# A change to a kernel

A Trainium2 kernel in raw Bass for eight cores. Each change is traced through the code before it is run; then its result is given, and at the end why.

## The inputs

From the reference program:

~~~python
D_MODEL = 1024
BATCH = 16
SEQ = 256
DEPTH = 1
DEC_BATCH = 2
DEC_SEQ = 1024
PAST_LEN = 256
GRID_W = 64
HEAD_DIM = 64
H_A = 8
H_B = 8
KV_B = 2
G_B = H_B // KV_B
W_A = H_A * HEAD_DIM
W_B = H_B * HEAD_DIM
KV_W_B = KV_B * HEAD_DIM
MIX_WIDTH = W_A + W_B
IN_WIDTH = 3 * W_A + W_B + 2 * KV_W_B
NA_ROWS = 8
NA_COLS = 16
SWA_WINDOW = 128
BLOCK = 128
D_FF = 2816
ROPE_THETA = 10000.0
EPS = 1e-6
NEG_INF = -1e30
def setup_inputs(seed: int = 0) -> dict:
    key = jax.random.key(seed)
    ks = jax.random.split(key, 24)
    nrm = lambda k, shape, s: jax.random.normal(k, shape, jnp.float32) * s
    gain = lambda k, shape: 1.0 + 0.01 * jax.random.normal(k, shape, jnp.float32)
    return {
        'x_prompt': nrm(ks[0], (BATCH, SEQ, D_MODEL), 1.0),
        'x_sample': nrm(ks[1], (DEC_BATCH, DEC_SEQ, D_MODEL), 1.0),
        'cache_a_k': nrm(ks[2], (DEC_BATCH, DEPTH, PAST_LEN, H_A, HEAD_DIM), 1.0),
        'cache_a_v': nrm(ks[3], (DEC_BATCH, DEPTH, PAST_LEN, H_A, HEAD_DIM), 1.0),
        'cache_b_k': nrm(ks[4], (DEC_BATCH, DEPTH, PAST_LEN, KV_B, HEAD_DIM), 1.0),
        'cache_b_v': nrm(ks[5], (DEC_BATCH, DEPTH, PAST_LEN, KV_B, HEAD_DIM), 1.0),
        'c': nrm(ks[6], (DEC_BATCH, D_MODEL), 1.0),
        'c_ctx': nrm(ks[7], (D_MODEL,), 1.0),
        'w_mod': nrm(ks[8], (DEPTH, D_MODEL, 6 * D_MODEL), 0.5 * D_MODEL ** -0.5),
        'b_mod': nrm(ks[9], (DEPTH, 6 * D_MODEL), 0.01),
        'g_mix_pre': gain(ks[10], (DEPTH, D_MODEL)),
        'g_mix_post': gain(ks[11], (DEPTH, D_MODEL)),
        'g_ffn_pre': gain(ks[12], (DEPTH, D_MODEL)),
        'g_ffn_post': gain(ks[13], (DEPTH, D_MODEL)),
        'w_in': nrm(ks[14], (DEPTH, D_MODEL, IN_WIDTH), D_MODEL ** -0.5),
        'rpb_a': nrm(ks[15], (DEPTH, H_A, 2 * NA_ROWS - 1, 2 * NA_COLS - 1), 0.1),
        'sink_b': nrm(ks[16], (DEPTH, KV_B, G_B), 0.5),
        'g_grp_a': gain(ks[17], (DEPTH, W_A)),
        'g_grp_b': gain(ks[18], (DEPTH, W_B)),
        'w_out': nrm(ks[19], (DEPTH, MIX_WIDTH, D_MODEL), MIX_WIDTH ** -0.5),
        'w_up': nrm(ks[20], (DEPTH, D_MODEL, 2 * D_FF), D_MODEL ** -0.5),
        'conv_w': nrm(ks[21], (DEPTH, 3, 2 * D_FF), 3 ** -0.5),
        'conv_b': nrm(ks[22], (DEPTH, 2 * D_FF), 0.01),
        'w_down': nrm(ks[23], (DEPTH, D_FF, D_MODEL), D_FF ** -0.5),
    }
~~~

## The kernel

This version passes the check below. Parts that the changes do not touch are left out, as marked.

~~~python
import numpy as np
import concourse.bass as bass
import concourse.mybir as mybir
from concourse.bass_utils import run_bass_kernel_spmd
F32 = mybir.dt.float32
BF16 = mybir.dt.bfloat16
AF = mybir.ActivationFunctionType
ALU = mybir.AluOpType
EPS = 1e-6
NEG = -30000.0
D = 1024
NW = 768
NO = 258
NKB = 514
DFF = 2816
NPAIR = 22
NWU = 14
NH2 = 772
HBW = 1161
SWW = 774
IN_SPECS = [
    ("xp", [512, D]), ("xw", [NW, D]), ("xh", [2, D]),
# ... lines 23 to 29 left out
OUT_SPECS = [
# ... lines 31 to 34 left out
class Sem:
    def __init__(self, nc, name, plan):
        self.h = nc.alloc_semaphore(name)
        self.name = name
        self.plan = plan
        self.n = 0
    def tick(self, key, n=1):
        self.n += n
        self.plan[(self.name, key)] = self.n
        return n
    def at(self, key):
        return self.plan[(self.name, key)] if self.plan["full"] else self.plan.get((self.name, key), 1)
class Eng:
    def __init__(self, e):
        self.e = e
        self.seen = {}
    def wait_ge(self, sem, key):
        v = sem.at(key)
        if self.seen.get(sem.name, 0) < v:
            self.e.wait_ge(sem.h, v)
            self.seen[sem.name] = v
class Arena:
    def __init__(self, nc, lo, hi):
        self.nc, self.pos, self.hi = nc, lo, hi
    def take(self, name, shape, dtype, align=32):
        size = int(np.prod(shape[1:])) * mybir.dt.size(dtype)
        t = self.nc.alloc_sbuf_tensor_at(name, list(shape), dtype, offset=self.pos)
        self.pos += (size + align - 1) // align * align
        assert self.pos <= self.hi, (name, self.pos, self.hi)
        return t
def h2col(t):
    return 128 * t + t // 2 + (1 if t >= 4 else 0)
PAIRS_O = [4, 5, 6, 7, 0, 1, 2, 3]
UNITS_O = [(i, part) for i in PAIRS_O for part in (("c0", "c1", "b1", "b2") if i >= 4 else ("c0", "c1", "u1", "u2", "u3"))]
NUP = 16
def oa_segs(part):
    return {
        "c0": (258, [("C", 0, 0, 258, 0)]),
        "c1": (258, [("C", 1, 0, 258, 0)]),
        "u1": (452, [("W", 0, 0, 129, 0), ("W", 1, 0, 257, 129), ("W", 5, 193, 258, 386), ("W", 5, 0, 1, 451)]),
        "u2": (451, [("W", 2, 0, 258, 0), ("W", 4, 65, 258, 258)]),
        "u3": (258, [("W", 3, 0, 258, 0)]),
        "b1": (388, [("B", 0, 0, 129, 0), ("B", 1, 0, 257, 129), ("X", 0, 0, 258, 386)]),
        "b2": (386, [("B", 2, 1, 258, 0), ("B", 3, 129, 258, 257)]),
    }[part]
def unit_of(u):
    return (u // 8, u % 8, None) if u < NUP else (2,) + UNITS_O[u - NUP]
def first_of_pair(u):
    return u < NUP or unit_of(u)[2] == "c0"
def last_of_pair(u):
    return u < NUP or unit_of(u)[2] in ("b2", "u3")
def pair_no(u):
    return u if u < NUP else NUP + PAIRS_O.index(unit_of(u)[1])
def group_no(n):
    return n // 4
def attn(lo, hi):
    out, late = [], []
    for u in range(lo, hi + 2):
        st = []
        if u < hi:
            st.append(("qk", u))
        if u - 2 >= lo:
            st.append(("pv", u - 2))
            if last_of_pair(u - 2):
                n = pair_no(u - 2)
                st.append(("fin", n))
                if n % 4 == 3:
                    late.append((len(out) + 1, ("gn", n // 4)))
        st += [x for k, x in late if k == len(out)]
        out.append(st)
    out.append([x for k, x in late if k == len(out)])
    return out
def schedule():
    s = [("ns", 0), ("ns", 1), ("tp", 0), ("ns", 2), ("tp", 1), ("ns", 3), ("tp", 2), ("tp", 3)]
    s += [("cm", 2), ("cm", 3), ("cm", 0), ("cm", 1), ("mod", 0, 0)]
    s += [("kv", t) for t in range(4)] + [("K", t) for t in range(4)]
    for c in range(4):
        s += [("qa", c), ("KT", c)]
    s += [("V", t) for t in range(4)] + [("qb", 0), ("qb", 1), ("qb", 2), ("ns", 4), ("qb", 3), ("ns", 5), ("tp", 4)]
    wp = [("kaW", c, 0) for c in range(4)] + [("kaW", c, 1) for c in range(4)] + [("qaO", c) for c in range(4)]
    wp += [("gt", 4), ("gt", 5)] + [("vaW", t) for t in range(6)]
    wp += [("qbO", c) for c in range(4)] + [("kbW", 0), ("kbW", 1), ("vbW",), ("vx",)]
    rows_in = [[("ns", 6), ("tp", 5)], [("ns", 7), ("tp", 6), ("mod", 1, 0)], [("ns", 8), ("tp", 7)], [("ns", 9), ("tp", 8)], [("tp", 9), ("mod", 1, 1)]]
    pa = attn(0, NUP)
    done = 0
    for k, st in enumerate(pa):
        s += st
        if k < len(rows_in):
            s += rows_in[k]
        if k >= 3:
            upto = (k - 2) * len(wp) // (len(pa) - 3)
            s += wp[done:upto]
            done = upto
    fill = [[("wo", 0, 0)], [("wo", 0, 1), ("cm", 6)], [("wo", 1, 0), ("ns", 10)], [("wo", 1, 1), ("cm", 7), ("t2", 0)],
            [("wo", 2, 0), ("ns", 11)], [("wo", 2, 1), ("t2", 1), ("cm", 8)], [("cm", 9), ("wo", 3, 0), ("ns", 12)],
            [("wo", 3, 1), ("t2", 2), ("mod2",)]]
    n = 0
    for st in attn(NUP, NUP + len(UNITS_O)):
        for x in st:
            s.append(x)
            if x[0] == "fin":
                s += fill[n]
                n += 1
    s += [("ns", 13), ("gt", 10), ("gt", 11), ("t2", 3), ("m2P",)]
    s += [("wo", 6, 0), ("wo", 6, 1), ("wo", 4, 0), ("wo", 4, 1), ("ns", 14), ("wo", 5, 0), ("wo", 5, 1), ("ns", 15)]
    s += [("up", 0), ("t2", 6), ("up", 1), ("ns", 16), ("t2", 4), ("up", 2), ("t2", 5), ("m2O",)]
    return s
SCHED = schedule()
UP_PP = [3, 0, 1, 2]
def bank_table():
    banks, before, owner = {}, {}, {}
    tn = pn = sn = an = 0
    for st in SCHED:
        k = st[0]
        if k in ("ns", "mod", "mod2", "m2P", "m2O", "fin"):
            continue
        if k == "cm" and st[1] < 4:
            b = (st[1] % 2,)
# ... lines 153 to 155 left out
        elif k in ("K", "kv", "qa", "V", "qb"):
            b = (4 + pn % 4,)
            pn += 1
        elif k in ("qk", "gn"):
# ... lines 160 to 166 left out
        elif k == "wo" and st[1] in (4, 5):
            b = (2 * (st[1] - 4) + st[2],)
        elif k == "t2" and st[1] >= 4:
            b = (4,) if st[1] in (6, 5) else (5,)
        elif k == "up":
            b = (2 * UP_PP[st[1]], 2 * UP_PP[st[1]] + 1)
        else:
            b = (6 + an % 2,)
            an += 1
        banks[st] = b
# ... lines 177 to 182 left out
        before[st] = prev
    return banks, before, owner
BANKS, BEFORE, LAST_OWNER = bank_table()
def evict_table():
    ev, n = {}, 0
    for st in SCHED:
        k = st[0]
        if k in ("K", "kv", "qa", "KT", "V", "qb", "tp"):
            ev[st] = "act" if n % 2 else "dve"
            n += 1
        elif k in ("qaO", "kaW", "vbW", "vx", "vaW"):
            ev[st] = "act" if n % 3 == 0 else "dve"
            n += 1
        elif k == "t2":
            ev[st] = "act" if st[1] in (1, 3, 6) else "dve"
    return ev
EV = evict_table()
ROPES = [st for st in SCHED if st[0] in ("qbO", "kbW")]
Y_OF_NORM = {10: 0, 11: 1, 12: 2, 13: 3, 14: 6, 15: 4, 16: 5}
NORM_OF_Y = {y: i for i, y in Y_OF_NORM.items()}
def emit(nc, plan):
    di = {n: nc.dram_tensor(n, list(sh), F32, kind="ExternalInput") for n, sh in IN_SPECS}
    do = {n: nc.dram_tensor(n, list(sh), F32, kind="ExternalOutput") for n, sh in OUT_SPECS}
    pp = [nc.alloc_psum_tensor("pp%d" % i, [128, 1024], F32) for i in range(4)]
    ps = [pp[i // 2].ap()[:, 512 * (i % 2):512 * (i % 2) + 512] for i in range(8)]
    psb = [pp[i // 2].ap().bitcast(BF16)[:, 1024 * (i % 2):1024 * (i % 2) + 1024] for i in range(8)]
    pe, act, dve, pool, sp = Eng(nc.tensor), Eng(nc.scalar), Eng(nc.vector), Eng(nc.gpsimd), Eng(nc.sync)
    def sem(name):
        return Sem(nc, name, plan)
    pe_tp, pe_cm, pe_pj, pe_qk, pe_pv, pe_gn, pe_wo, pe_up, pe_down = (
        sem("pe_" + x) for x in ("tp", "cm", "pj", "qk", "pv", "gn", "wo", "up", "down"))
    act_norm, act_ev, act_attn, act_y, act_ffn = (sem("act_" + x) for x in ("norm", "ev", "attn", "y", "ffn"))
    dve_norm, dve_ev, dve_attn, dve_y, dve_ffn = (sem("dve_" + x) for x in ("norm", "ev", "attn", "y", "ffn"))
    pool_cast, pool_rope, pool_sq, pool_a = (sem("pool_" + x) for x in ("cast", "rope", "sq", "a"))
    l_id, l_cst, l_rope, l_ckv, l_swm, l_wo, l_wd, l_xh = (sem("l_" + x) for x in ("id", "cst", "rope", "ckv", "swm", "wo", "wd", "xh"))
    l_xp = [sem("l_xp%d" % i) for i in range(4)]
    l_xw = [sem("l_xw%d" % i) for i in range(6)]
# ... lines 220 to 223 left out
    l_bg = [sem("l_bg%d" % i) for i in range(2)]
    l_gate = [sem("l_gate%d" % i) for i in range(2)]
# ... lines 226 to 229 left out
    identb = keep.take("identb", [128, 128], BF16)
# ... lines 231 to 235 left out
    AB = keep.take("AB", [128, 2, 2, 16], F32)
    smN = keep.take("smN", [128, 4, 4], F32)
    smY = keep.take("smY", [128, 4, 4], F32)
# ... lines 239 to 241 left out
    Gbc = keep.take("Gbc", [128, 2, D], F32)
# ... lines 243 to 253 left out
    wo = wo_.take("wo", [128, 8, D], BF16)
# ... lines 255 to 259 left out
    QT_O = q.take("QT_O", [128, 8, NO], BF16)
    KT_W = q.take("KT_W", [128, 4, NW], BF16)
    KB_W = q.take("KB_W", [128, NKB], BF16, 64)
    V_W = q.take("V_W", [128, 6, 512], BF16)
    V_B = q.take("V_B", [128, 512], BF16)
    V_X = q.take("V_X", [128, 128], BF16)
    KT_C = q.take("KT_C", [128, 5, 256], BF16)
    V_C = q.take("V_C", [128, 2, 640], BF16)
# ... lines 268 to 270 left out
    PT = [a.take("PT%d" % i, [128, 2, 512], BF16) for i in range(4)]
    k_lo = a.pos
    OT = [a.take("OT%d" % i, [128, 4, NO], F32) for i in range(2)]
    v_lo = a.pos
    OTnP = a.take("OTnP", [128, 8, 512], BF16)
    rt_lo = a.pos
    OTnO = a.take("OTnO", [128, 8, NO], BF16, 128)
    rt_hi = a.pos
    sq = a.take("sq", [128, 4, NO], BF16, 64)
# ... lines 280 to 283 left out
    ytmp = [a.take("ytmp%d" % i, [128, D], F32) for i in range(2)]
    yjunk = [a.take("yjunk%d" % i, [128, 512], BF16) for i in range(2)]
    xn_lo = a.pos
    xn = [a.take("xn%d" % i, [128, D], BF16) for i in range(2)]
# ... lines 288 to 297 left out
    bg = [bg_.take("bg0", [2, 2, 2, 512], F32)]
# ... lines 299 to 303 left out
    QT_P = p_.take("QT_P", [128, 8, 512], BF16)
    KT_P = p_.take("KT_P", [128, 5, 512], BF16)
    V_P = p_.take("V_P", [128, 4, 640], BF16)
# ... lines 307 to 311 left out
    HB = [hb_.take("HB%d" % i, [128, 2, HBW], BF16) for i in range(2)]
# ... lines 313 to 315 left out
    h2T = h2_.take("h2T", [128, 8, NH2], BF16)
    sw_ = Arena(nc, tail + 9344 + 12352, END)
    SWM = sw_.take("SWM", [128, SWW], BF16)
# ... lines 319 to 323 left out
    fytmp = [fy_.take("fytmp%d" % i, [128, D], F32) for i in range(2)]
    fyjunk = [fy_.take("fyjunk%d" % i, [128, 512], BF16) for i in range(2)]
# ... lines 326 to 329 left out
    flg = cst[:, 188:190]
# ... lines 331 to 333 left out
    def norm_rows(i):
        if i < 4:
            return xP[:, i, :], 128
        if i < 10:
            t = i - 4
            return (xO[:, t - 2, :] if t in (2, 3) else xws[t if t < 2 else t - 2][:]), 128
        return y_rows(Y_OF_NORM[i])[0:2]
    def y_rows(y):
        if y < 4:
            return xP[:, y, :], 128, 0
        if y < 6:
            return xO[:, y - 4, :], 128, 1
        return xH[0:2, :], 2, 1
    wup_v = di["w_up"].ap()
    wmod_v = di["w_mod"].ap().rearrange("(k p) n -> p k n", p=128)
    MOD_SLOT = {2: 0, 3: 1, 0: 2, 1: 3}
    def mod_slot(jc):
        return MOD_SLOT[jc] if jc < 4 else jc % 2
    def tensor_program():
        def bank_free(st):
            for p in BEFORE.get(st, []):
                k = p[0]
                if k == "cm" or k == "gt":
                    pe.wait_ge(dve_norm, p)
                elif k in ("qbO", "kbW"):
                    pe.wait_ge(dve_ev, p)
                elif k == "qk":
                    pe.wait_ge(act_attn, ("exp", p[1]))
                elif k == "gn":
                    pe.wait_ge(act_attn, ("gnln", p[1]))
                elif k == "pv":
                    if not (st[0] == "pv" and pair_no(st[1]) == pair_no(p[1])):
                        pe.wait_ge(dve_attn, ("ot", pair_no(p[1])))
                elif k == "wo":
                    pe.wait_ge(dve_y, ("yst", p[1]))
                elif EV[p] == "act":
                    pe.wait_ge(act_ev, p)
                else:
                    pe.wait_ge(dve_ev, p)
        def transposes(st, i):
            p = norm_rows(i)[1]
            pe.wait_ge(l_id, "all")
            pe.wait_ge(dve_norm, ("xn", i))
            for kc in range(8):
                ins = pe.e.transpose(out=psb[BANKS[st][0]][:, kc * 128:kc * 128 + p], in_=xn[i % 2][0:p, kc * 128:(kc + 1) * 128], identity=identb[0:p, 0:p])
            ins.then_inc(pe_tp.h, pe_tp.tick(st))
        def contract(pb, lhsT, rhs, first=None):
            for kc in range(8):
                if first is not None:
                    pe.wait_ge(first[kc], (first[8], kc))
                ins = pe.e.matmul(pb, lhsT=lhsT(kc), rhs=rhs(kc), start=(kc == 0), stop=(kc == 7))
            return ins
# ... lines 386 to 425 left out
        def condition(st):
            jc = st[1]
            pe.wait_ge(act_norm, "sT")
            pe.wait_ge(l_wm[mod_slot(jc)], jc)
            for ct in range(4):
                o = (jc % 2) * 8 + ct * 2
                for kc in range(8):
                    ins = pe.e.matmul(ps[BANKS[st][0]][:, o:o + 2], lhsT=wm[mod_slot(jc)][:, kc, ct * 128:(ct + 1) * 128], rhs=sT[:, kc, :],
                                      start=(kc == 0), stop=(kc == 7))
            ins.then_inc(pe_cm.h, pe_cm.tick(st))
        def gate(st):
            jc = st[1]
            pe.wait_ge(l_wm[mod_slot(jc)], jc)
            for kc in range(8):
                ins = pe.e.matmul(ps[BANKS[st][0]][0:2, :], lhsT=sT[:, kc, :], rhs=wm[mod_slot(jc)][:, kc, :], start=(kc == 0), stop=(kc == 7))
            ins.then_inc(pe_cm.h, pe_cm.tick(st))
# ... lines 442 to 536 left out
        def up_part(u, lo, hi):
            g, gv = u // 2, u % 2
            pu = pp[UP_PP[u % 4]]
            for kc in range(8):
                ins = pe.e.matmul(pu[:, lo:hi], lhsT=wu[g % NWU][:, kc, gv, :], rhs=h2T[:, kc, lo:hi], start=(kc == 0), stop=(kc == 7))
            return ins
        for st in SCHED:
# ... lines 544 to 580 left out
            elif k == "up":
                pe.wait_ge(dve_norm, "h2P")
                pe.wait_ge(l_wu[st[1] // 2], st[1] // 2)
                up_part(st[1], 0, 512)
        pe.wait_ge(dve_norm, "h2O")
        for u in range(2 * NPAIR):
            g, gv = u // 2, u % 2
            pe.wait_ge(l_wu[g % NWU], g)
            if u >= 4:
# ... lines 590 to 607 left out
    def y_banks(y):
        if y < 7:
            return [ps[BANKS[("wo", y, hf)][0]] for hf in range(2)]
        b = 2 * UP_PP[(y - 7) % 4]
        return [ps[b], ps[b + 1]]
    def evict(eng, st, scaled, plain):
        k = st[0]
        pb = ps[BANKS[st][0]]
        pbt = psb[BANKS[st][0]]
# ... lines 617 to 631 left out
            dst, c0 = (hT_P, 128 * i) if i < 4 else (hT_W, 128 * (i - 4))
            return plain(dst[:, :, c0:c0 + 128], pbt[:, :].rearrange("p (c n) -> p c n", c=8))
        if k == "t2":
            src = pbt[:, :].rearrange("p (c n) -> p c n", c=8)
            if st[1] == 6:
                return plain(h2T[:, :, 514:NH2:257], src[:, :, 0:2])
            c0 = h2col(st[1])
            return plain(h2T[:, :, c0:c0 + 128], src)
        if k == "qaO":
            return scaled(QT_O[:, st[1], :], pb[:, 0:NO])
        if k == "kaW":
# ... lines 643 to 645 left out
        if k == "vbW":
            return plain(V_B[:], pb[:, :])
        return plain(V_X[0:2, :], pb[0:2, 0:128])
    def scalar_program():
        def scaled(o, i):
            return act.e.activation(out=o, in_=i, func=AF.Copy, scale=0.125)
        def plain(o, i):
            return act.e.activation(out=o, in_=i, func=AF.Copy)
        def norm_stats(i):
# ... lines 655 to 660 left out
            else:
                act.wait_ge(dve_y, ("x", Y_OF_NORM[i], 1))
            if i >= 4:
                act.wait_ge(dve_norm, ("xn", i - 4))
            if i < 4:
                act.e.activation(out=junk[0:p, :], in_=rows_, func=AF.Square, accum_out=sm[:, 0:1]).then_inc(act_norm.h, act_norm.tick(("ssq", i)))
                act.wait_ge(dve_norm, "eps")
                act.wait_ge(act_norm, ("ssq", i))
            else:
                act.wait_ge(dve_norm, ("ssq", i))
            act.e.activation(out=sm[:, 1:2], in_=sm[:, 0:1], func=AF.Ln, scale=1.0 / D, bias=epsb[0:p, 0:1]).then_inc(act_norm.h, act_norm.tick(("ln", i)))
            act.wait_ge(act_norm, ("ln", i))
            act.e.activation(out=sm[:, 1:2], in_=sm[:, 1:2], func=AF.Exp, scale=-0.5).then_inc(act_norm.h, act_norm.tick(("rstd", i)))
        def post_stats(y, hf, pe_sem, junk_):
            _, p, _ = y_rows(y) if y < 7 else (None, 128, None)
            sm = smY[0:p, y % 4, :]
            act.wait_ge(pe_sem, (y, hf))
            if y >= 4:
                act.wait_ge(dve_y, ("yst", PRIOR[y]))
            act.e.activation(out=junk_[hf][0:p, :], in_=y_banks(y)[hf][0:p, :], func=AF.Square,
                             accum_out=sm[:, hf:hf + 1]).then_inc(act_y.h, act_y.tick(("ysq", y, hf)))
            if hf == 0:
                return
            act.wait_ge(dve_y, ("half", y))
            act.wait_ge(act_y, ("ysq", y, 1))
            act.e.activation(out=sm[:, 3:4], in_=sm[:, 1:2], func=AF.Ln, scale=1.0 / D, bias=sm[:, 2:3]).then_inc(act_y.h, act_y.tick(("yln", y)))
            act.wait_ge(act_y, ("yln", y))
            act.e.activation(out=sm[:, 3:4], in_=sm[:, 3:4], func=AF.Exp, scale=-0.5).then_inc(act_y.h, act_y.tick(("yrs", y)))
        act.wait_ge(l_cst, "all")
        act.e.activation(out=sT[:], in_=condT, func=AF.Silu).then_inc(act_norm.h, act_norm.tick("sT"))
        act.e.activation(out=esT[:], in_=sinkT, func=AF.Exp).then_inc(act_norm.h, act_norm.tick("es"))
        for st in SCHED:
# ... lines 693 to 710 left out
            elif k == "fin":
# ... lines 712 to 720 left out
                R = Rb[n % 2][:, 0:w]
# ... lines 722 to 731 left out
            elif k == "gn":
# ... lines 733 to 737 left out
                act.e.activation(out=rg[:, 0:w], in_=ps[BANKS[st][0]][:, 0:w], func=AF.Ln, scale=1.0 / 512,
                                 bias=epsb[:, 0:1]).then_inc(act_attn.h, act_attn.tick(("gnln", g)))
                act.wait_ge(act_attn, ("gnln", g))
                act.e.activation(out=rg[:, 0:w], in_=rg[:, 0:w], func=AF.Exp, scale=-0.5).then_inc(act_attn.h, act_attn.tick(("rg", g)))
            elif k == "wo":
                post_stats(st[1], st[2], pe_wo, yjunk)
        for g in range(NPAIR):
            for gv in range(2):
                u, ch = 2 * g + gv, g + NPAIR * gv
# ... lines 747 to 751 left out
            act.wait_ge(dve_ffn, ("taps", 2 * g))
            act.e.activation(out=ta[g % 2][0][:], in_=ta[g % 2][0][:], func=AF.Silu).then_inc(act_ffn.h, act_ffn.tick(("silu", g)))
        for d in range(6):
            for hf in range(2):
                post_stats(7 + d, hf, pe_down, fyjunk)
    PRIOR = {4: 0, 5: 1, 6: 2, 7: 3, 8: 4, 9: 5, 10: 6, 11: 7, 12: 8}
    def vector_program():
        def scaled(o, i):
            return dve.e.tensor_scalar_mul(out=o, in0=i, scalar1=0.125)
        def plain(o, i):
            return dve.e.tensor_copy(out=o, in_=i)
        def norm_scale(i):
            rows_, p = norm_rows(i)
            if i >= 10:
                dve.wait_ge(pool_rope, "end")
                dve.wait_ge(dve_y, ("x", Y_OF_NORM[i], 1))
            if not (i < 4):
                if i < 10:
                    dve.wait_ge(l_xw[i - 4], "in")
                if i >= 4:
# ... lines 772 to 777 left out
            dve.e.tensor_scalar_mul(out=xn[i % 2][0:p, :], in0=rows_, scalar1=smN[0:p, i % 4, 1:2]).then_inc(dve_norm.h, dve_norm.tick(("xn", i)))
        def modulate(dst, w, kc, rr):
            return dve.e.tensor_scalar(out=dst, in0=dst, scalar1=AB[:, w, 0, 2 * kc + rr:2 * kc + rr + 1],
                                       scalar2=AB[:, w, 1, 2 * kc + rr:2 * kc + rr + 1], op0=ALU.mult, op1=ALU.add)
        def scales(w):
            dve.wait_ge(dve_norm, ("cm", 6 * w + 3))
            dve.e.scalar_tensor_tensor(out=AB[:, w, 0, :], in0=AB[:, w, 0, :], scalar=1.0, in1=gcol[:, w, :],
                                       op0=ALU.add, op1=ALU.mult).then_inc(dve_norm.h, dve_norm.tick("AB%d" % w))
        def post_norm(y, hf, yt):
            rows_, p, rr = y_rows(y) if y < 7 else (y_rows(y - 7)[0], 128, 0 if y < 11 else 1)
            which = 0 if y < 7 else 1
            sm = smY[0:p, y % 4, :]
            if hf == 0:
                dve.wait_ge(act_y, ("ysq", y, 0))
                dve.e.tensor_scalar(out=sm[:, 2:3], in0=sm[:, 0:1], scalar1=1.0 / D, scalar2=EPS, op0=ALU.mult,
                                    op1=ALU.add).then_inc(dve_y.h, dve_y.tick(("half", y)))
                return
            dve.wait_ge(l_gate[which], "all")
            if y == 6:
                dve.wait_ge(l_xh, "in")
            dve.wait_ge(act_y, ("yrs", y))
            banks = y_banks(y)
            for h in range(2):
                sl = slice(h * 512, (h + 1) * 512)
                ins = dve.e.scalar_tensor_tensor(out=yt[0:p, sl], in0=banks[h][0:p, :], scalar=sm[:, 3:4], in1=Gbc[0:p, rr, sl],
                                                 op0=ALU.mult, op1=ALU.mult)
                ins.then_inc(dve_y.h, dve_y.tick(("yst", y) if h else ("yst0", y)))
            for h in range(2):
                sl = slice(h * 512, (h + 1) * 512)
                dve.wait_ge(dve_y, ("yst", y) if h else ("yst0", y))
                dve.e.tensor_tensor(out=rows_[:, sl], in0=rows_[:, sl], in1=yt[0:p, sl], op=ALU.add).then_inc(dve_y.h, dve_y.tick(("x", y, h)))
        dve.e.memset(ones64[:], 1.0)
        dve.e.memset(onesb[:], 1.0)
        dve.e.memset(V_X[:], 0.0)
        dve.e.memset(epsb[:], EPS).then_inc(dve_norm.h, dve_norm.tick("eps"))
        for st in SCHED:
# ... lines 814 to 830 left out
            elif k == "mod":
# ... lines 832 to 838 left out
                else:
                    g = st[2]
                    for t in range(4 + 3 * g, 7 + 3 * g):
                        dve.wait_ge(act_ev if EV[("tp", t)] == "act" else dve_ev, ("tp", t))
                    for kc in range(8):
                        modulate(hT_W[:, kc, 384 * g:384 * g + 384], 0, kc, 1).then_inc(dve_norm.h, dve_norm.tick(("hW%d" % g, kc)))
            elif k == "gt":
                jc = st[1]
                w, hf = jc // 6, jc % 2
                dve.wait_ge(l_bg[w], "all")
                dve.wait_ge(pe_cm, st)
                dve.e.tensor_tensor(out=bg[w][:, hf, 0, :], in0=ps[BANKS[st][0]][0:2, :], in1=bg[w][:, hf, 0, :],
# ... lines 851 to 896 left out
                                                     op0=ALU.mult, op1=ALU.mult)
                ins.then_inc(dve_attn.h, dve_attn.tick(("otn", g)))
            elif k == "wo":
                post_norm(st[1], st[2], ytmp[st[1] % 2])
            elif k == "m2P":
                dve.wait_ge(dve_norm, "AB1")
                dve.wait_ge(dve_norm, ("cm", 7))
                for t in range(4):
                    dve.wait_ge(act_ev if EV[("t2", t)] == "act" else dve_ev, ("t2", t))
                dve.e.memset(h2T[:, :, 256:514:257], 0.0)
                for kc in range(8):
                    ins = modulate(h2T[:, kc, 0:514].rearrange("p (s n) -> p s n", s=2)[:, :, 0:256], 1, kc, 0)
                ins.then_inc(dve_norm.h, dve_norm.tick("h2P"))
            elif k == "m2O":
                for t in (4, 5, 6):
                    dve.wait_ge(act_ev if EV[("t2", t)] == "act" else dve_ev, ("t2", t))
                for kc in range(8):
                    ins = modulate(h2T[:, kc, 514:NH2], 1, kc, 1)
                ins.then_inc(dve_norm.h, dve_norm.tick("m2O"))
                dve.wait_ge(dve_norm, "m2O")
                dve.e.tensor_scalar_mul(out=h2T[:, :, 514:515], in0=h2T[:, :, 514:515], scalar1=flg[:, 0:1])
                dve.e.tensor_scalar_mul(out=h2T[:, :, NH2 - 1:NH2], in0=h2T[:, :, NH2 - 1:NH2], scalar1=flg[:, 1:2]).then_inc(dve_norm.h, dve_norm.tick("h2O"))
        for u in range(2 * NPAIR):
            g, gv = u // 2, u % 2
            pu, t_, ch = pp[UP_PP[u % 4]], ta[g % 2][gv], g + NPAIR * gv
# ... lines 922 to 925 left out
            dve.e.scalar_tensor_tensor(out=t_[:, 0:NH2 - 1], in0=pu[:, 1:NH2], scalar=cwT[:, ch, 2:3], in1=t_[:, 0:NH2 - 1],
                                       op0=ALU.mult, op1=ALU.add).then_inc(dve_ffn.h, dve_ffn.tick(("taps", u)))
        for d in range(6):
            for hf in range(2):
                post_norm(7 + d, hf, fytmp[d % 2])
    def gpsimd_program():
        def load_mod(jc):
            slot = mod_slot(jc)
            pool.e.dma_start(out=wm[slot][:], in_=wmod_v[:, :, jc * 512:(jc + 1) * 512]).then_inc(l_wm[slot].h, l_wm[slot].tick(jc, 16))
        def load_w(k, src):
            pool.e.dma_start(out=w_s[k][:], in_=src.rearrange("(k p) n -> p k n", p=128)).then_inc(l_w[k].h, l_w[k].tick("all", 16))
        def load_hb(i):
            pool.e.dma_start(out=HB[i % 2][:].rearrange("p h n -> p (h n)"), in_=di["nabias"].ap()[i]).then_inc(l_hb[i % 2].h, l_hb[i % 2].tick(i, 16))
        def load_up(g):
            pool.e.dma_start(out=wu[g % NWU][:].rearrange("p k v n -> p (k v n)"), in_=wup_v[g]).then_inc(l_wu[g % NWU].h, l_wu[g % NWU].tick(g, 16))
        def load_down(k):
            pool.e.dma_start(out=wd[:, 2 * k:2 * k + 2, :].rearrange("p g n -> p (g n)"), in_=di["w_down"].ap()[k]).then_inc(l_wd.h, l_wd.tick("all", 16))
# ... lines 943 to 957 left out
        for st in SCHED:
# ... lines 959 to 1008 left out
                    i = n - NUP - 4
                    pool.wait_ge(pe_qk, NUP + UNITS_O.index((i, "u3")))
                    load_hb(i + 2)
            elif st == ("wo", 5, 1):
                while nwu < 10:
                    load_up(nwu)
                    nwu += 1
# ... lines 1016 to 1027 left out
    LAST_PROJ = [st for st in SCHED if st[0] in ("qaO", "kaW", "qbO", "kbW", "vbW", "vx", "vaW")][-1]
    def sync_program():
        def load_x(dst, src, sem_):
            sp.e.dma_start(out=dst, in_=src).then_inc(sem_.h, sem_.tick("in", 16))
        sp.e.dma_start(out=cst[:], in_=di["cst"].ap()).then_inc(l_cst.h, l_cst.tick("all", 16))
        for t in range(4):
            load_x(xP[:, t, :], di["xp"].ap()[t * 128:(t + 1) * 128, :], l_xp[t])
        sp.e.dma_start(out=bg[0][:].rearrange("r h b n -> r (h b n)"), in_=di["gateb"].ap()[0]).then_inc(l_bg[0].h, l_bg[0].tick("all", 16))
        load_x(xH[:], di["xh"].ap(), l_xh)
        for st in SCHED:
# ... lines 1038 to 1053 left out
            elif k == "gt":
                w, hf = st[1] // 6, st[1] % 2
                if w == 1:
                    for y in (6, 4, 5):
                        sp.wait_ge(dve_y, ("yst", y))
                sp.wait_ge(dve_norm, ("gate", st[1]))
                for rr in range(2):
                    src = bass.AP(bg[w], rr * 2048 + hf * 1024, [[2048, 1], [0, 128], [1, 512]])
                    sp.e.dma_start(out=Gbc[:, rr, hf * 512:(hf + 1) * 512], in_=src).then_inc(l_gate[w].h, l_gate[w].tick("all", 16))
            elif st == ("qk", NUP + len(UNITS_O) - 1):
                sp.wait_ge(pe_qk, st[1])
# ... lines 1065 to 1078 left out
def build_program():
    plan = {"full": False}
    emit(bass.Bass("TRN2", target_bir_lowering=False), plan)
    plan["full"] = True
    nc = bass.Bass("TRN2", target_bir_lowering=False)
    emit(nc, plan)
    return nc
def _window(j):
    if j in (1, 2):
        rows = [4 * j - 4 + k for k in range(12)]
    elif j == 0:
        rows = [4, 5, 6, 7, 0, 1, 2, 3, 4, 5, 6, 7]
    else:
        rows = [8, 9, 10, 11, 12, 13, 14, 15, 8, 9, 10, 11]
    win = np.concatenate([64 * r + np.arange(64) for r in rows])
    if j >= 2:
        win[752:768] = 64 * (4 * j - 5) + np.arange(48, 64)
    return win
# ... lines 1097 to 1104 left out
        for _, t, q0, q1, off in runs:
# ... lines 1106 to 1126 left out
        for src, t, q0, q1, off in runs:
# ... lines 1128 to 1133 left out
def _rope(pos):
    inv = (1.0 / (10000.0 ** (np.arange(16, dtype=np.float32) / 16))).astype(np.float32)
    cos = np.zeros((64, len(pos)), np.float32)
    sin = np.zeros((64, len(pos)), np.float32)
    for d in range(64):
        ang = ((pos // 64 if d < 32 else pos % 64).astype(np.float32) * inv[d % 16]).astype(np.float32)
        cos[d] = np.cos(ang)
        sin[d] = np.sin(ang) * (-1.0 if d % 32 < 16 else 1.0)
    return np.stack([np.concatenate([cos, cos], 0), np.concatenate([sin, sin], 0)], 1)
_CACHE = {}
def kernel(x_prompt, x_sample, cache_a_k, cache_a_v, cache_b_k, cache_b_v, c, c_ctx,
# ... lines 1145 to 1179 left out
    for core in range(8):
# ... lines 1181 to 1191 left out
        bias = np.full((8, 128, HBW), NEG, np.float32)
# ... lines 1193 to 1209 left out
    res = run_bass_kernel_spmd(nc, in_maps, core_ids=list(range(8)))
    R = res.results
# ... lines 1212 to 1220 left out
~~~

## The check

Each version is built for the chip and then run in the instruction-level simulator with its race detector on. The run must end, and the outputs must be finite and agree with the reference within bounds. A version can fail by a data race, a semaphore race, a deadlock, NaN or inf, wrong values, a read of memory that it has not written, or a refusal by the build. The simulator fills memory that was never written with NaN and refuses most reads of bytes that still belong to an earlier tile.

## Change 1, to the kernel above

~~~diff
--- before.py
+++ after.py
@@ -125,19 +125,22 @@
             upto = (k - 2) * len(wp) // (len(pa) - 3)
             s += wp[done:upto]
             done = upto
-    fill = [[("wo", 0, 0)], [("wo", 0, 1), ("cm", 6)], [("wo", 1, 0), ("ns", 10)], [("wo", 1, 1), ("cm", 7), ("t2", 0)],
-            [("wo", 2, 0), ("ns", 11)], [("wo", 2, 1), ("t2", 1), ("cm", 8)], [("cm", 9), ("wo", 3, 0), ("ns", 12)],
-            [("wo", 3, 1), ("t2", 2), ("mod2",)]]
-    n = 0
+    fill = [[("wo", 0, 0)], [("wo", 0, 1)], [("cm", 6), ("cm", 7), ("wo", 1, 0), ("ns", 10)], [("wo", 1, 1)],
+            [("cm", 8), ("t2", 0), ("wo", 2, 0), ("ns", 11)], [("wo", 2, 1)], [("cm", 9), ("t2", 1), ("wo", 3, 0), ("ns", 12)],
+            [("wo", 3, 1), ("mod2",)]]
+    n, res = 0, []
     for st in attn(NUP, NUP + len(UNITS_O)):
+        s += res
+        res = []
         for x in st:
             s.append(x)
             if x[0] == "fin":
                 s += fill[n]
+                res = [("res", y[1]) for y in fill[n] if y[0] == "wo" and y[2] == 1]
                 n += 1
-    s += [("ns", 13), ("gt", 10), ("gt", 11), ("t2", 3), ("m2P",)]
-    s += [("wo", 6, 0), ("wo", 6, 1), ("wo", 4, 0), ("wo", 4, 1), ("ns", 14), ("wo", 5, 0), ("wo", 5, 1), ("ns", 15)]
-    s += [("up", 0), ("t2", 6), ("up", 1), ("ns", 16), ("t2", 4), ("up", 2), ("t2", 5), ("m2O",)]
+    s += [("res", 3), ("ns", 13), ("gt", 10), ("gt", 11), ("t2", 2), ("t2", 3), ("m2P",)]
+    s += [("wo", 6, 0), ("wo", 6, 1), ("wo", 4, 0), ("res", 6), ("wo", 4, 1), ("ns", 14), ("wo", 5, 0), ("res", 4), ("wo", 5, 1), ("ns", 15)]
+    s += [("up", 0), ("res", 5), ("t2", 6), ("up", 1), ("ns", 16), ("t2", 4), ("up", 2), ("t2", 5)]
     return s
 SCHED = schedule()
 UP_PP = [3, 0, 1, 2]
@@ -146,7 +149,7 @@
     tn = pn = sn = an = 0
     for st in SCHED:
         k = st[0]
-        if k in ("ns", "mod", "mod2", "m2P", "m2O", "fin"):
+        if k in ("ns", "mod", "mod2", "m2P", "res", "fin"):
             continue
         if k == "cm" and st[1] < 4:
             b = (st[1] % 2,)
@@ -167,7 +170,7 @@
         elif k == "wo" and st[1] in (4, 5):
             b = (2 * (st[1] - 4) + st[2],)
         elif k == "t2" and st[1] >= 4:
-            b = (4,) if st[1] in (6, 5) else (5,)
+            b = (4, 5)
         elif k == "up":
             b = (2 * UP_PP[st[1]], 2 * UP_PP[st[1]] + 1)
         else:
@@ -194,7 +197,7 @@
             ev[st] = "act" if n % 3 == 0 else "dve"
             n += 1
         elif k == "t2":
-            ev[st] = "act" if st[1] in (1, 3, 6) else "dve"
+            ev[st] = "both" if st[1] >= 4 else "act" if st[1] % 2 else "dve"
     return ev
 EV = evict_table()
 ROPES = [st for st in SCHED if st[0] in ("qbO", "kbW")]
@@ -213,7 +216,7 @@
         sem("pe_" + x) for x in ("tp", "cm", "pj", "qk", "pv", "gn", "wo", "up", "down"))
     act_norm, act_ev, act_attn, act_y, act_ffn = (sem("act_" + x) for x in ("norm", "ev", "attn", "y", "ffn"))
     dve_norm, dve_ev, dve_attn, dve_y, dve_ffn = (sem("dve_" + x) for x in ("norm", "ev", "attn", "y", "ffn"))
-    pool_cast, pool_rope, pool_sq, pool_a = (sem("pool_" + x) for x in ("cast", "rope", "sq", "a"))
+    pool_cast, pool_rope, pool_sq, pool_gate, pool_a = (sem("pool_" + x) for x in ("cast", "rope", "sq", "gate", "a"))
     l_id, l_cst, l_rope, l_ckv, l_swm, l_wo, l_wd, l_xh = (sem("l_" + x) for x in ("id", "cst", "rope", "ckv", "swm", "wo", "wd", "xh"))
     l_xp = [sem("l_xp%d" % i) for i in range(4)]
     l_xw = [sem("l_xw%d" % i) for i in range(6)]
@@ -271,6 +274,7 @@
     PT = [a.take("PT%d" % i, [128, 2, 512], BF16) for i in range(4)]
     k_lo = a.pos
     OT = [a.take("OT%d" % i, [128, 4, NO], F32) for i in range(2)]
+    graw = Arena(nc, k_lo, a.pos).take("graw", [2, 2, 512], F32)
     v_lo = a.pos
     OTnP = a.take("OTnP", [128, 8, 512], BF16)
     rt_lo = a.pos
@@ -353,7 +357,9 @@
         def bank_free(st):
             for p in BEFORE.get(st, []):
                 k = p[0]
-                if k == "cm" or k == "gt":
+                if k == "gt" and p[1] >= 10:
+                    pe.wait_ge(act_norm, p)
+                elif k == "cm" or k == "gt":
                     pe.wait_ge(dve_norm, p)
                 elif k in ("qbO", "kbW"):
                     pe.wait_ge(dve_ev, p)
@@ -365,7 +371,10 @@
                     if not (st[0] == "pv" and pair_no(st[1]) == pair_no(p[1])):
                         pe.wait_ge(dve_attn, ("ot", pair_no(p[1])))
                 elif k == "wo":
-                    pe.wait_ge(dve_y, ("yst", p[1]))
+                    pe.wait_ge(dve_y, ("yfree", p[1], p[2]))
+                elif EV[p] == "both":
+                    pe.wait_ge(act_norm, ("h2O", p[1]))
+                    pe.wait_ge(dve_norm, ("h2O", p[1]))
                 elif EV[p] == "act":
                     pe.wait_ge(act_ev, p)
                 else:
@@ -375,7 +384,8 @@
             pe.wait_ge(l_id, "all")
             pe.wait_ge(dve_norm, ("xn", i))
             for kc in range(8):
-                ins = pe.e.transpose(out=psb[BANKS[st][0]][:, kc * 128:kc * 128 + p], in_=xn[i % 2][0:p, kc * 128:(kc + 1) * 128], identity=identb[0:p, 0:p])
+                b, o = (BANKS[st][0], kc) if len(BANKS[st]) == 1 else (BANKS[st][kc % 2], kc // 2)
+                ins = pe.e.transpose(out=psb[b][:, o * 128:o * 128 + p], in_=xn[i % 2][0:p, kc * 128:(kc + 1) * 128], identity=identb[0:p, 0:p])
             ins.then_inc(pe_tp.h, pe_tp.tick(st))
         def contract(pb, lhsT, rhs, first=None):
             for kc in range(8):
@@ -583,6 +593,7 @@
                 pe.wait_ge(l_wu[st[1] // 2], st[1] // 2)
                 up_part(st[1], 0, 512)
         pe.wait_ge(dve_norm, "h2O")
+        pe.wait_ge(act_norm, ("h2O", 5))
         for u in range(2 * NPAIR):
             g, gv = u // 2, u % 2
             pe.wait_ge(l_wu[g % NWU], g)
@@ -632,11 +643,8 @@
             dst, c0 = (hT_P, 128 * i) if i < 4 else (hT_W, 128 * (i - 4))
             return plain(dst[:, :, c0:c0 + 128], pbt[:, :].rearrange("p (c n) -> p c n", c=8))
         if k == "t2":
-            src = pbt[:, :].rearrange("p (c n) -> p c n", c=8)
-            if st[1] == 6:
-                return plain(h2T[:, :, 514:NH2:257], src[:, :, 0:2])
             c0 = h2col(st[1])
-            return plain(h2T[:, :, c0:c0 + 128], src)
+            return plain(h2T[:, :, c0:c0 + 128], pbt[:, :].rearrange("p (c n) -> p c n", c=8))
         if k == "qaO":
             return scaled(QT_O[:, st[1], :], pb[:, 0:NO])
         if k == "kaW":
@@ -646,6 +654,10 @@
         if k == "vbW":
             return plain(V_B[:], pb[:, :])
         return plain(V_X[0:2, :], pb[0:2, 0:128])
+    def h2_cols(y, kc):
+        st = ("t2", y)
+        src = psb[BANKS[st][kc % 2]][:, kc // 2 * 128:kc // 2 * 128 + (2 if y == 6 else 128)]
+        return h2T[:, kc, 514:NH2:257] if y == 6 else h2T[:, kc, h2col(y):h2col(y) + 128], src
     def scalar_program():
         def scaled(o, i):
             return act.e.activation(out=o, in_=i, func=AF.Copy, scale=0.125)
@@ -662,7 +674,7 @@
                 act.wait_ge(dve_y, ("x", Y_OF_NORM[i], 1))
             if i >= 4:
                 act.wait_ge(dve_norm, ("xn", i - 4))
-            if i < 4:
+            if i < 4 or i > 14:
                 act.e.activation(out=junk[0:p, :], in_=rows_, func=AF.Square, accum_out=sm[:, 0:1]).then_inc(act_norm.h, act_norm.tick(("ssq", i)))
                 act.wait_ge(dve_norm, "eps")
                 act.wait_ge(act_norm, ("ssq", i))
@@ -671,18 +683,19 @@
             act.e.activation(out=sm[:, 1:2], in_=sm[:, 0:1], func=AF.Ln, scale=1.0 / D, bias=epsb[0:p, 0:1]).then_inc(act_norm.h, act_norm.tick(("ln", i)))
             act.wait_ge(act_norm, ("ln", i))
             act.e.activation(out=sm[:, 1:2], in_=sm[:, 1:2], func=AF.Exp, scale=-0.5).then_inc(act_norm.h, act_norm.tick(("rstd", i)))
-        def post_stats(y, hf, pe_sem, junk_):
-            _, p, _ = y_rows(y) if y < 7 else (None, 128, None)
-            sm = smY[0:p, y % 4, :]
+        def post_squares(y, hf, pe_sem, junk_):
+            p = 2 if y == 6 else 128
             act.wait_ge(pe_sem, (y, hf))
-            if y >= 4:
-                act.wait_ge(dve_y, ("yst", PRIOR[y]))
+            act.wait_ge(dve_y, ("x", PRIOR[y], 1))
             act.e.activation(out=junk_[hf][0:p, :], in_=y_banks(y)[hf][0:p, :], func=AF.Square,
-                             accum_out=sm[:, hf:hf + 1]).then_inc(act_y.h, act_y.tick(("ysq", y, hf)))
-            if hf == 0:
-                return
+                             accum_out=smY[0:p, y % 4, hf:hf + 1]).then_inc(act_y.h, act_y.tick(("ysq", y, hf)))
+        def post_rstd(y):
+            sm = smY[0:2 if y == 6 else 128, y % 4, :]
             act.wait_ge(dve_y, ("half", y))
-            act.wait_ge(act_y, ("ysq", y, 1))
+            if y < 4:
+                act.wait_ge(dve_y, ("ysq", y, 1))
+            else:
+                act.wait_ge(act_y, ("ysq", y, 1))
             act.e.activation(out=sm[:, 3:4], in_=sm[:, 1:2], func=AF.Ln, scale=1.0 / D, bias=sm[:, 2:3]).then_inc(act_y.h, act_y.tick(("yln", y)))
             act.wait_ge(act_y, ("yln", y))
             act.e.activation(out=sm[:, 3:4], in_=sm[:, 3:4], func=AF.Exp, scale=-0.5).then_inc(act_y.h, act_y.tick(("yrs", y)))
@@ -740,7 +753,21 @@
                 act.wait_ge(act_attn, ("gnln", g))
                 act.e.activation(out=rg[:, 0:w], in_=rg[:, 0:w], func=AF.Exp, scale=-0.5).then_inc(act_attn.h, act_attn.tick(("rg", g)))
             elif k == "wo":
-                post_stats(st[1], st[2], pe_wo, yjunk)
+                if st[1] >= 4:
+                    post_squares(st[1], st[2], pe_wo, yjunk)
+                if st[2] == 1:
+                    post_rstd(st[1])
+            elif k == "gt" and st[1] >= 10:
+                act.wait_ge(pe_cm, st)
+                act.e.activation(out=graw[:, st[1] % 2, :], in_=ps[BANKS[st][0]][0:2, :], func=AF.Copy).then_inc(act_norm.h, act_norm.tick(st))
+            elif k == "t2" and st[1] >= 4:
+                y = st[1]
+                act.wait_ge(pe_tp, st)
+                act.wait_ge(dve_norm, "AB1")
+                for kc in range(1, 8, 2):
+                    dst, src = h2_cols(y, kc)
+                    ins = act.e.activation(out=dst, in_=src, func=AF.Identity, bias=AB[:, 1, 1, 2 * kc + 1:2 * kc + 2], scale=AB[:, 1, 0, 2 * kc + 1:2 * kc + 2])
+                ins.then_inc(act_norm.h, act_norm.tick(("h2O", y)))
         for g in range(NPAIR):
             for gv in range(2):
                 u, ch = 2 * g + gv, g + NPAIR * gv
@@ -753,8 +780,10 @@
             act.e.activation(out=ta[g % 2][0][:], in_=ta[g % 2][0][:], func=AF.Silu).then_inc(act_ffn.h, act_ffn.tick(("silu", g)))
         for d in range(6):
             for hf in range(2):
-                post_stats(7 + d, hf, pe_down, fyjunk)
+                post_squares(7 + d, hf, pe_down, fyjunk)
+            post_rstd(7 + d)
     PRIOR = {4: 0, 5: 1, 6: 2, 7: 3, 8: 4, 9: 5, 10: 6, 11: 7, 12: 8}
+    assert all(y - PRIOR[y] == 4 for y in PRIOR)
     def vector_program():
         def scaled(o, i):
             return dve.e.tensor_scalar_mul(out=o, in0=i, scalar1=0.125)
@@ -765,7 +794,7 @@
             if i >= 10:
                 dve.wait_ge(pool_rope, "end")
                 dve.wait_ge(dve_y, ("x", Y_OF_NORM[i], 1))
-            if not (i < 4):
+            if not (i < 4 or i > 14):
                 if i < 10:
                     dve.wait_ge(l_xw[i - 4], "in")
                 if i >= 4:
@@ -783,29 +812,40 @@
             dve.wait_ge(dve_norm, ("cm", 6 * w + 3))
             dve.e.scalar_tensor_tensor(out=AB[:, w, 0, :], in0=AB[:, w, 0, :], scalar=1.0, in1=gcol[:, w, :],
                                        op0=ALU.add, op1=ALU.mult).then_inc(dve_norm.h, dve_norm.tick("AB%d" % w))
-        def post_norm(y, hf, yt):
-            rows_, p, rr = y_rows(y) if y < 7 else (y_rows(y - 7)[0], 128, 0 if y < 11 else 1)
-            which = 0 if y < 7 else 1
-            sm = smY[0:p, y % 4, :]
+        def post_gate(y, hf, yt):
+            p, rr = (y_rows(y) if y < 7 else y_rows(y - 7))[1:3]
+            which, sl = 0 if y < 7 else 1, slice(hf * 512, (hf + 1) * 512)
+            sm, bank = smY[0:p, y % 4, :], y_banks(y)[hf][0:p, :]
+            half = lambda: dve.e.tensor_scalar(out=sm[:, 2:3], in0=sm[:, 0:1], scalar1=1.0 / D, scalar2=EPS, op0=ALU.mult,
+                                               op1=ALU.add).then_inc(dve_y.h, dve_y.tick(("half", y)))
+            if y < 4:
+                dve.wait_ge(l_gate[0], "all")
+                dve.wait_ge(pe_wo, (y, hf))
+                dve.e.tensor_copy(out=yt[0:p, sl], in_=bank).then_inc(dve_y.h, dve_y.tick(("yfree", y, hf)))
+                dve.wait_ge(dve_y, ("yfree", y, hf))
+                dve.e.scalar_tensor_tensor(out=yjunk[hf][0:p, :], in0=yt[0:p, sl], scalar=1.0, in1=yt[0:p, sl], op0=ALU.mult, op1=ALU.mult,
+                                           accum_out=sm[:, hf:hf + 1]).then_inc(dve_y.h, dve_y.tick(("ysq", y, hf)))
+                dve.wait_ge(dve_y, ("ysq", y, hf))
+                if hf == 0:
+                    half()
+                dve.e.tensor_tensor(out=yt[0:p, sl], in0=yt[0:p, sl], in1=Gbc[0:p, rr, sl], op=ALU.mult).then_inc(dve_y.h, dve_y.tick(("yst", y) if hf else ("yst0", y)))
+                return
+            dve.wait_ge(act_y, ("ysq", y, hf))
             if hf == 0:
-                dve.wait_ge(act_y, ("ysq", y, 0))
-                dve.e.tensor_scalar(out=sm[:, 2:3], in0=sm[:, 0:1], scalar1=1.0 / D, scalar2=EPS, op0=ALU.mult,
-                                    op1=ALU.add).then_inc(dve_y.h, dve_y.tick(("half", y)))
-                return
+                half()
             dve.wait_ge(l_gate[which], "all")
+            dve.e.tensor_tensor(out=yt[0:p, sl], in0=bank, in1=Gbc[0:p, rr, sl], op=ALU.mult).then_inc(dve_y.h, dve_y.tick(("yst", y) if hf else ("yst0", y)))
+            plan[("dve_y", ("yfree", y, hf))] = dve_y.n
+        def post_add(y, yt):
+            rows_, p = y_rows(y if y < 7 else y - 7)[0:2]
             if y == 6:
                 dve.wait_ge(l_xh, "in")
             dve.wait_ge(act_y, ("yrs", y))
-            banks = y_banks(y)
+            dve.wait_ge(dve_y, ("yst", y))
             for h in range(2):
                 sl = slice(h * 512, (h + 1) * 512)
-                ins = dve.e.scalar_tensor_tensor(out=yt[0:p, sl], in0=banks[h][0:p, :], scalar=sm[:, 3:4], in1=Gbc[0:p, rr, sl],
-                                                 op0=ALU.mult, op1=ALU.mult)
-                ins.then_inc(dve_y.h, dve_y.tick(("yst", y) if h else ("yst0", y)))
-            for h in range(2):
-                sl = slice(h * 512, (h + 1) * 512)
-                dve.wait_ge(dve_y, ("yst", y) if h else ("yst0", y))
-                dve.e.tensor_tensor(out=rows_[:, sl], in0=rows_[:, sl], in1=yt[0:p, sl], op=ALU.add).then_inc(dve_y.h, dve_y.tick(("x", y, h)))
+                dve.e.scalar_tensor_tensor(out=rows_[:, sl], in0=yt[0:p, sl], scalar=smY[0:p, y % 4, 3:4], in1=rows_[:, sl],
+                                           op0=ALU.mult, op1=ALU.add).then_inc(dve_y.h, dve_y.tick(("x", y, h)))
         dve.e.memset(ones64[:], 1.0)
         dve.e.memset(onesb[:], 1.0)
         dve.e.memset(V_X[:], 0.0)
@@ -842,7 +882,7 @@
                         dve.wait_ge(act_ev if EV[("tp", t)] == "act" else dve_ev, ("tp", t))
                     for kc in range(8):
                         modulate(hT_W[:, kc, 384 * g:384 * g + 384], 0, kc, 1).then_inc(dve_norm.h, dve_norm.tick(("hW%d" % g, kc)))
-            elif k == "gt":
+            elif k == "gt" and st[1] < 6:
                 jc = st[1]
                 w, hf = jc // 6, jc % 2
                 dve.wait_ge(l_bg[w], "all")
@@ -897,7 +937,9 @@
                                                      op0=ALU.mult, op1=ALU.mult)
                 ins.then_inc(dve_attn.h, dve_attn.tick(("otn", g)))
             elif k == "wo":
-                post_norm(st[1], st[2], ytmp[st[1] % 2])
+                post_gate(st[1], st[2], ytmp[st[1] % 2])
+            elif k == "res":
+                post_add(st[1], ytmp[st[1] % 2])
             elif k == "m2P":
                 dve.wait_ge(dve_norm, "AB1")
                 dve.wait_ge(dve_norm, ("cm", 7))
@@ -907,15 +949,20 @@
                 for kc in range(8):
                     ins = modulate(h2T[:, kc, 0:514].rearrange("p (s n) -> p s n", s=2)[:, :, 0:256], 1, kc, 0)
                 ins.then_inc(dve_norm.h, dve_norm.tick("h2P"))
-            elif k == "m2O":
-                for t in (4, 5, 6):
-                    dve.wait_ge(act_ev if EV[("t2", t)] == "act" else dve_ev, ("t2", t))
-                for kc in range(8):
-                    ins = modulate(h2T[:, kc, 514:NH2], 1, kc, 1)
-                ins.then_inc(dve_norm.h, dve_norm.tick("m2O"))
-                dve.wait_ge(dve_norm, "m2O")
-                dve.e.tensor_scalar_mul(out=h2T[:, :, 514:515], in0=h2T[:, :, 514:515], scalar1=flg[:, 0:1])
-                dve.e.tensor_scalar_mul(out=h2T[:, :, NH2 - 1:NH2], in0=h2T[:, :, NH2 - 1:NH2], scalar1=flg[:, 1:2]).then_inc(dve_norm.h, dve_norm.tick("h2O"))
+            elif k == "t2" and st[1] >= 4:
+                y = st[1]
+                dve.wait_ge(pe_tp, st)
+                for kc in range(0, 8, 2):
+                    dst, src = h2_cols(y, kc)
+                    ins = dve.e.tensor_scalar(out=dst, in0=src, scalar1=AB[:, 1, 0, 2 * kc + 1:2 * kc + 2], scalar2=AB[:, 1, 1, 2 * kc + 1:2 * kc + 2],
+                                              op0=ALU.mult, op1=ALU.add)
+                ins.then_inc(dve_norm.h, dve_norm.tick(("h2O", y)))
+                if y == 4:
+                    dve.wait_ge(act_norm, ("h2O", 6))
+                    dve.wait_ge(dve_norm, ("h2O", 6))
+                    dve.e.tensor_scalar_mul(out=h2T[:, :, 514:515], in0=h2T[:, :, 514:515], scalar1=flg[:, 0:1])
+                    dve.e.tensor_scalar_mul(out=h2T[:, :, NH2 - 1:NH2], in0=h2T[:, :, NH2 - 1:NH2], scalar1=flg[:, 1:2]).then_inc(dve_norm.h, dve_norm.tick("ends"))
+                plan[("dve_norm", "h2O")] = dve_norm.n
         for u in range(2 * NPAIR):
             g, gv = u // 2, u % 2
             pu, t_, ch = pp[UP_PP[u % 4]], ta[g % 2][gv], g + NPAIR * gv
@@ -927,7 +974,8 @@
                                        op0=ALU.mult, op1=ALU.add).then_inc(dve_ffn.h, dve_ffn.tick(("taps", u)))
         for d in range(6):
             for hf in range(2):
-                post_norm(7 + d, hf, fytmp[d % 2])
+                post_gate(7 + d, hf, fytmp[d % 2])
+            post_add(7 + d, fytmp[d % 2])
     def gpsimd_program():
         def load_mod(jc):
             slot = mod_slot(jc)
@@ -1009,6 +1057,13 @@
                     i = n - NUP - 4
                     pool.wait_ge(pe_qk, NUP + UNITS_O.index((i, "u3")))
                     load_hb(i + 2)
+            elif k == "gt" and st[1] >= 10:
+                hf = st[1] % 2
+                pool.wait_ge(l_bg[1], "all")
+                pool.wait_ge(act_norm, st)
+                pool.e.tensor_tensor(out=graw[:, hf, :], in0=graw[:, hf, :], in1=bg[1][:, hf, 0, :], op=ALU.add).then_inc(pool_gate.h, pool_gate.tick(("sum", st[1])))
+                pool.wait_ge(pool_gate, ("sum", st[1]))
+                pool.e.tensor_tensor(out=bg[1][:, hf, 0, :], in0=graw[:, hf, :], in1=bg[1][:, hf, 1, :], op=ALU.mult).then_inc(pool_gate.h, pool_gate.tick(("gate", st[1])))
             elif st == ("wo", 5, 1):
                 while nwu < 10:
                     load_up(nwu)
@@ -1056,7 +1111,7 @@
                 if w == 1:
                     for y in (6, 4, 5):
                         sp.wait_ge(dve_y, ("yst", y))
-                sp.wait_ge(dve_norm, ("gate", st[1]))
+                sp.wait_ge(dve_norm if w == 0 else pool_gate, ("gate", st[1]))
                 for rr in range(2):
                     src = bass.AP(bg[w], rr * 2048 + hf * 1024, [[2048, 1], [0, 128], [1, 512]])
                     sp.e.dma_start(out=Gbc[:, rr, hf * 512:(hf + 1) * 512], in_=src).then_inc(l_gate[w].h, l_gate[w].tick("all", 16))
~~~

### Trace

1. The diff, hunk by hunk.
- `schedule`: `fill` is reordered. `res` steps are emitted at the top of the next attention step, and the tail gets `res` 3, 6, 4, 5. `m2O` is gone.
- `bank_table`, `evict_table`: `res` owns no bank. `t2` 4, 5, 6 take banks (4, 5) and EV "both".
- Semaphore `pool_gate` is new. `graw` [2,2,512] F32 lies over `OT` from `k_lo`.
- PE: `bank_free` learns `gt` >= 10, `yfree` and "both". Transposes split over two banks. There is a second wait before the FFN.
- `evict` loses the `t2` 6 case and `h2_cols` is new.
- ACT: squares for norms 15 and 16, `post_squares`/`post_rstd`, the copy to `graw`, and odd-kc modulation into `h2T`.
- DVE: `post_gate`/`post_add`, even-kc modulation, flag columns.
- Pool: gate sum and product. SP: waits on `pool_gate`.

2. `graw`: 2·512·4 = 4096 bytes per partition, while OT0 has 4·258·4 = 4128, so it fits inside OT0. Could ACT write it while OT0 is live? The "an" banks alternate in the order wo 3,0; wo 3,1; gt 10; gt 11; so gt 10 takes the bank of wo 3,0 and PE waits for `("yfree", 3, 0)`. That DVE copy comes after fin 22, while gn 4 runs in the step after fin 19. DVE is a strict FIFO, so `otn` 4 is issued earlier. Which OT each group uses is in lines left out; with group parity OT0 is finished with. The printed lines show no conflict.

3. Gate chain: ACT copies PSUM to `graw` and ticks `act_norm` gt 10. Pool waits for that and for `l_bg[1]`, adds, waits for its own `("sum", 10)`, and multiplies into `bg[1][:, hf, 0, :]`. SP reads offset rr·2048 + hf·1024, which is that slice, after `pool_gate` `("gate", 10)`. Pool touches SBUF only, as the Trainium skill's PSUM page demands. Closed.

4. `t2` 6, 4, 5: kc%2 chooses bank 4 or 5, and kc//2 reaches 3, so 512 bf16 are used per bank. DVE reads bank 4 and ACT bank 5, so the two readers never share a bank. The next transpose waits for both `h2O` ticks of the previous owner. Columns: y 4 takes 515–642, y 5 takes 643–770, y 6 takes 514 and 771. The flag multiply waits for both halves of y 6. `plan[("dve_norm", "h2O")]` ends at the tick of y 5, and PE also waits for ACT's `("h2O", 5)`. Unit 3 needs banks 4 and 5 and follows both waits. Closed.

5. `yfree`: for y < 4 it ticks after the copy to `yt`, the only read of the bank. For y >= 4 it is set to the tick of the product, which follows ACT's `ysq` through a wait. Every key is defined before it is used in the full pass. `smY` slot y%4 is reused after `("x", PRIOR[y], 1)`; the assert confirms the distance 4. `yjunk` passes from DVE to ACT at wo 6: PE issues wo 6,0 after t2 3, which needed `xn` 13, and norm 13 follows `x` of y 3. Closed.

6. Norms 15 and 16 on ACT: the square waits for `x` of y 4 or y 5 and Ln waits for `("ssq", i)`. Where `junk` lies is in lines left out; so is the rest of `norm_scale`. No finding rests on them.

7. Order of `ns` against `res`. Fin 16 gives wo 0,0; fin 17 gives wo 0,1 and sets res = [res 0]; the next step emits res 0, and ns 10 comes at fin 18. In the middle, fin 19 sets res 1, and ns 11 is at fin 20. xn slots: ns 12 follows t2 0, ns 13 follows t2 1, ns 14 follows t2 2, ns 15 follows t2 3, ns 16 follows t2 6. No cycle shows.

8. The last trip. The last unit is (3, "u3"), index hi-1. In `attn` it reaches pv and fin at u = hi+1, the last u of `range(lo, hi + 2)`. Is that the last step returned? No: `out.append([x for k, x in late if k == len(out)])` adds one more, holding gn 5, because pair 23 has 23 % 4 == 3. So fin 23 appends `fill[7]`, containing wo 3,1, and sets res = [("res", 3)]. The extra iteration then executes `s += res` before gn 5. After the loop, `s += [("res", 3), ("ns", 13), ...` adds it again. SCHED therefore holds res 3 twice.

9. What the second one does. `post_add(3, ytmp[1])` writes `rows_ = yt * rstd + rows_`, with `rows_` being `xP[:, 3, :]`. ytmp[1] still holds the gated y 3, because y 5 writes it only later. So tile 3 gets the residual twice: x + 2·g·y·rstd instead of x + g·y·rstd. No guard removes the duplicate: the DVE loop calls `post_add` for each `res`. The semaphore counts stay consistent, as both emissions tick and the later value of `("x", 3, 1)` wins. Nothing hangs.

10. Is the second add ordered behind the first? Its waits are `act_y` `("yrs", 3)` and `dve_y` `("yst", 3)`, both already in `seen`, so no instruction is emitted. It reads `xP[:, 3, :]` that the first add wrote, with only gn 5's work between. That work follows ACT's rg 5, which descends from gn 5 on PE, the squares and the `ot` of pair 23, all issued before the first add; so that chain does not carry the first add's completion. Nothing printed waits on the first `x` tick of y 3 in between. Lines of the gn branch are left out, but no printed dependency gives one.

11. Does same-engine order suffice? The Trainium skill's VectorE page says the DRAIN does not make a same-engine read-after-write safe, and that a semaphore or an intervening DVE op removes the stale read. On silicon the otn work in between would likely do. A detector that goes by semaphores has no edge, though. The kernel itself waits on DVE ticks across long distances: `dve.wait_ge(dve_norm, ("cm", 7))` in m2P, `("x", Y_OF_NORM[i], 1)` in `norm_scale`. Such waits are present wherever printed DVE code reads what DVE wrote, which fits a detector that asks for them.

12. Forecast. The certain fault is the doubled `("res", 3)`. Its second execution reads `xP` tile 3 with no semaphore edge to the first one's write, so a data race on that tile should be reported in the run, before outputs are compared. If the detector accepts DVE queue order there, tile 3 of the prompt rows comes out with the mix residual counted twice, and the failure is finite wrong values. Steps 2 to 7 found no other fault in the printed lines.

Verdict before the run: it fails with a data race (chance of passing: 4 in 100).

### Result

The version failed with a data race.

~~~text
RaceCondition: Single-core race (core 0)
READ(xP_53) without proper synchronization with prior op WRITE(xP_53) which is DVE instruction #187, but this READ is only synchronized with DVE instructions through #186.
Prior Instruction I-4059 : DVE TensorScalarPtr out=[dt.float32@xP_53_set+3072:[[4096, 128], [1, 512]]] in=[dt.float32@ytmp1_107_set:[[1024, 128], [1, 512]], dt.float32@smY_52_set+15:[[16, 128], [1, 1]], dt.float32@xP_53_set+3072:[[4096, 128], [1, 512]]] op0=AluOpType.mult reverse0=False op1=AluOpType.add reverse1=False apply_transpose=False is_tensor_scalar_addr=False is_scalar_tensor_tensor=True is_tensor_tensor_scan=False negate_second_output=False  update:S[dve_y]++1
Current Instruction I-4067 : DVE TensorScalarPtr out=[dt.float32@xP_53_set+3072:[[4096, 128], [1, 512]]] in=[dt.float32@ytmp1_107_set:[[1024, 128], [1, 512]], dt.float32@smY_52_set+15:[[16, 128], [1, 1]], dt.float32@xP_53_set+3072:[[4096, 128], [1, 512]]] op0=AluOpType.mult reverse0=False op1=AluOpType.add reverse1=False apply_transpose=False is_tensor_scalar_addr=False is_scalar_tensor_tensor=True is_tensor_tensor_scan=False negate_second_output=False  update:S[dve_y]++1
~~~

## Why change 1 failed

Another version passed the same check. Against the failing version:

~~~diff
--- before.py
+++ after.py
@@ -138,7 +138,7 @@
                 s += fill[n]
                 res = [("res", y[1]) for y in fill[n] if y[0] == "wo" and y[2] == 1]
                 n += 1
-    s += [("res", 3), ("ns", 13), ("gt", 10), ("gt", 11), ("t2", 2), ("t2", 3), ("m2P",)]
+    s += res + [("ns", 13), ("gt", 10), ("gt", 11), ("t2", 2), ("t2", 3), ("m2P",)]
     s += [("wo", 6, 0), ("wo", 6, 1), ("wo", 4, 0), ("res", 6), ("wo", 4, 1), ("ns", 14), ("wo", 5, 0), ("res", 4), ("wo", 5, 1), ("ns", 15)]
     s += [("up", 0), ("res", 5), ("t2", 6), ("up", 1), ("ns", 16), ("t2", 4), ("up", 2), ("t2", 5)]
     return s
@@ -274,7 +274,9 @@
     PT = [a.take("PT%d" % i, [128, 2, 512], BF16) for i in range(4)]
     k_lo = a.pos
     OT = [a.take("OT%d" % i, [128, 4, NO], F32) for i in range(2)]
-    graw = Arena(nc, k_lo, a.pos).take("graw", [2, 2, 512], F32)
+    g_ = Arena(nc, k_lo, a.pos)
+    graw = g_.take("graw", [2, 2, 512], F32)
+    ytmp2 = Arena(nc, k_lo + 4 * NO * 4, a.pos).take("ytmp2", [2, D], F32)
     v_lo = a.pos
     OTnP = a.take("OTnP", [128, 8, 512], BF16)
     rt_lo = a.pos
@@ -937,9 +939,9 @@
                                                      op0=ALU.mult, op1=ALU.mult)
                 ins.then_inc(dve_attn.h, dve_attn.tick(("otn", g)))
             elif k == "wo":
-                post_gate(st[1], st[2], ytmp[st[1] % 2])
+                post_gate(st[1], st[2], ytmp2 if st[1] == 6 else ytmp[st[1] % 2])
             elif k == "res":
-                post_add(st[1], ytmp[st[1] % 2])
+                post_add(st[1], ytmp2 if st[1] == 6 else ytmp[st[1] % 2])
             elif k == "m2P":
                 dve.wait_ge(dve_norm, "AB1")
                 dve.wait_ge(dve_norm, ("cm", 7))
~~~

The rule comes from the message: a DVE read must be synchronized with the earlier DVE write of the same bytes, and queue order does not count. `attn` ends with `out.append([x for k, x in late if k == len(out)])`, a step after the one with `fin` 23. That fin sets `res` to `("res", 3)`, the extra step runs `s += res`, and the tail's `s += [("res", 3), ...` adds it again.

Both `post_add(3, ytmp[1])` calls use `xP[:, 3, :]`, element 3·1024 = 3072. I-4059 is the first add's h = 0 half, DVE #187. I-4067 is the second's. Its waits on `("yrs", 3)` and `("yst", 3)` are already in `seen`, so none is emitted, and coverage stops at #186.

Hunk 1 writes `s += res`. The last trip has emptied `res`, so `res` 3 stands once: a cure. A chip would be harmed, since by the code the residual is added twice even with perfect ordering.

A second fault (not run) lies later: `wo` 4,0 writes `ytmp[0]` before `res` 6 reads y 6's rows there. Hunks 2 and 3 give y 6 its own `ytmp2`, 4096 bytes in the 4128 of `OT[1]`.

The trace in hindsight. Steps 8 to 10 decided it: the extra iteration, the doubled add, the waits already in `seen`. The message confirms them and settles step 11's doubt: queue order does not satisfy the detector.

Step 10 is wrong in "all issued before the first add": `gn` 5 stands after the first `res` 3 in SCHED. Its conclusion holds, as the message shows coverage only through #186.

Other numbers hold on recount: 4096 against 4128, columns 515–642, 643–770, 514 and 771. Step 5 checked `smY` and `yjunk` but not `ytmp`; so step 12's finding of no other fault missed `ytmp[0]`, overwritten between `wo` 6,1 and `res` 6. The passing version lacks that fault. Steps 2 and 6 left points on OT parity and `junk` to left-out lines.

To carry over. When a schedule generator defers a step to the next iteration, run its last trip, trailing extra step included, to see whether a hand-written flush emits it twice. When a use is deferred, check which steps now reuse its temporary in between.
